# A change to a kernel

A Trainium2 kernel in raw Bass. Each change is traced through the code before it is run; then its result is given, and at the end why.

## The inputs

From the reference program:

~~~python
D_MODEL = 1024
BATCH = 1
SEQ = 512
DEPTH = 1
HEAD_DIM = 64
MOBA_HEADS = 8
MOBA_BLOCK = 256
MOBA_TOPK = 3
SWA_Q_HEADS = 8
SWA_KV_HEADS = 2
SWA_WINDOW = 128
N_REL_BUCKETS = 32
REL_MAX_DISTANCE = 2048
D_FF = 4 * D_MODEL
Q_CHUNK = 128
NORM_EPS = 1e-6
MOBA_WIDTH = MOBA_HEADS * HEAD_DIM
SWA_Q_WIDTH = SWA_Q_HEADS * HEAD_DIM
SWA_KV_WIDTH = SWA_KV_HEADS * HEAD_DIM
N_ATTN_HEADS = MOBA_HEADS + SWA_Q_HEADS
IN_WIDTH = 3 * MOBA_WIDTH + SWA_Q_WIDTH + 2 * SWA_KV_WIDTH + 2 * D_MODEL
kernel_name = "hybrid_moba_swa_gated_block"
_drawn_inputs = setup_inputs
def setup_inputs(seed: int = 0) -> dict:
    key = jax.random.key(seed)
    ks = jax.random.split(key, 20)
    f32 = jnp.float32
    nrm = lambda k, shape, s: jax.random.normal(k, shape, f32) * s
    return {
        "x": nrm(ks[0], (BATCH, SEQ, D_MODEL), 1.0),
        "rel_bias": nrm(ks[1], (N_REL_BUCKETS, N_ATTN_HEADS), 0.5),
        "g_mix": 1.0 + nrm(ks[2], (DEPTH, D_MODEL), 0.02),
        "w_in": nrm(ks[3], (DEPTH, D_MODEL, IN_WIDTH), D_MODEL ** -0.5),
        "b_gate": nrm(ks[4], (DEPTH, 2 * D_MODEL), 0.02),
        "q_norm_a": 1.0 + nrm(ks[5], (DEPTH, HEAD_DIM), 0.02),
        "k_norm_a": 1.0 + nrm(ks[6], (DEPTH, HEAD_DIM), 0.02),
        "q_norm_b": 1.0 + nrm(ks[7], (DEPTH, HEAD_DIM), 0.02),
        "k_norm_b": 1.0 + nrm(ks[8], (DEPTH, HEAD_DIM), 0.02),
        "sinks": nrm(ks[9], (DEPTH, SWA_Q_HEADS), 0.5),
        "w_branch_a": nrm(ks[10], (DEPTH, MOBA_WIDTH, D_MODEL), MOBA_WIDTH ** -0.5),
        "w_branch_b": nrm(ks[11], (DEPTH, SWA_Q_WIDTH, D_MODEL), SWA_Q_WIDTH ** -0.5),
        "w_out": nrm(ks[12], (DEPTH, D_MODEL, D_MODEL), D_MODEL ** -0.5),
        "g_ffn": 1.0 + nrm(ks[13], (DEPTH, D_MODEL), 0.02),
        "w_ff1": nrm(ks[14], (DEPTH, D_MODEL, D_FF), D_MODEL ** -0.5),
        "w_ff2": nrm(ks[15], (DEPTH, D_FF, D_MODEL), D_FF ** -0.5),
    }
def setup_inputs(seed=0):
    import zlib
    import numpy as np
    out = dict(_drawn_inputs(seed))
    spreads = {}
    factors = {'g_mix': 8.0,
     'b_gate': 8.0,
     'q_norm_a': 8.0,
     'k_norm_a': 8.0,
     'q_norm_b': 8.0,
     'k_norm_b': 8.0,
     'sinks': 29.841,
     'g_ffn': 8.669}
    for name, (base, spread) in spreads.items():
        noise = np.random.default_rng([zlib.crc32(name.encode()), seed]).standard_normal(out[name].shape)
        drawn = base * np.exp(spread * noise) if base else spread * noise
        out[name] = __import__('jax').numpy.asarray(drawn.astype(out[name].dtype))
    for name, factor in factors.items():
        out[name] = (out[name] * factor).astype(out[name].dtype)
    return out
~~~

## The kernel

This version passes the check below. Parts that the changes do not touch are left out, as marked.

~~~python
import numpy as np
import concourse.bass as bass
from concourse import mybir
from contextlib import ExitStack
D, S, HD, DFF = 1024, 512, 64, 4096
P = 128
KT = D // P
QT = S // P
NBUCKET, MAXDIST, WINDOW = 32, 2048, 128
EPS = 1e-6
MASK = -1e30
NH = 16
N_QKV, N_GATE, N_BRANCH, N_OUT = 18, 16, 8, 8
G_GATE = N_QKV
G_BRANCH = G_GATE + N_GATE
G_OUT = G_BRANCH + N_BRANCH
G_FF = G_OUT + N_OUT
CHUNKS = 4
PER_CHUNK = 16
N_SLABS = G_FF + CHUNKS * PER_CHUNK
LATE = G_BRANCH + 2
LOOP_FROM = LATE + 2
RAW, WS = 4, 2
FIRST = 2
WARM_UP = 10
QKV_KIND = ["k", "q", "q", "v", "q", "v", "q", "v"] + ["k", "q"] * 4 + ["v"] * 2
QKV_TILE = [0, 1, 2, 0, 3, 1, 4, 2] + [5, 9, 6, 10, 7, 11, 8, 12] + [3, 4]
FIRST_A = 8
Y_B, Y_A = 1, 9
C_MIX, C_FFN, C_BGATE, C_NORM, C_SINK, N_PAR = 0, 8, 16, 32, 36, 44
T_A, T_B, N_TAB = 0, 640, 1024
STEPS = 4 * NH // 2
def norm_column(slab):
    return C_NORM + (0 if slab < FIRST_A else 2) + (QKV_KIND[slab] == "q")
def build(nc, x_t, slabs, params, table, onehot, tab_dram, out):
    F32, R = mybir.dt.float32, mybir.dt.float32r
    ALU, ACT = mybir.AluOpType, mybir.ActivationFunctionType
    ctx = ExitStack()
    with ctx:
        def sb(name, shape, dt):
            return ctx.enter_context(nc.sbuf_tensor(name, shape, dt))
        def sem(name):
            return ctx.enter_context(nc.semaphore(name))
        w_raw = sb("w_raw", [P, RAW, D], F32)
        w_hi, w_lo = sb("w_hi", [P, WS, D], R), sb("w_lo", [P, WS, D], R)
        x_hi, x_lo = sb("x_hi", [P, KT, S], R), sb("x_lo", [P, KT, S], R)
        qk_hi, qk_lo = sb("qk_hi", [P, 13, S], R), sb("qk_lo", [P, 13, S], R)
        v_parts = sb("v_parts", [P, 5, QT, 4, HD], R)
        store = sb("store", [P, 16, S], F32)
        pt_hi, pt_lo = sb("pt_hi", [P, QT, S], R), sb("pt_lo", [P, QT, S], R)
        y_both = sb("y_both", [P, S], F32)
        probs = sb("probs", [P, 4, S], F32)
        bias_m = sb("bias_m", [P, 4, S], F32)
        r_all = sb("r_all", [P, S], F32)
        ident = sb("ident", [P, P], F32)
# ... lines 56 to 58 left out
        softmax = sb("softmax", [P, 3, 8], F32)
        neg, den, rec = (softmax[:, j, :] for j in range(3))
        bank = [ctx.enter_context(nc.psum_tensor(f"bank{i}", [P, 512], F32)) for i in range(8)]
# ... lines 62 to 74 left out
        tmp_a, tmp_b = probs[:, 0, :], probs[:, 1, :]
        arrived = [sem(f"slab_arrived{i}") for i in range(RAW)]
# ... lines 77 to 81 left out
        out_stored = sem("out_stored")
        const_ready, ident_ready = sem("const_ready"), sem("ident_ready")
        par_ready = sem("par_ready")
        w_hi_ready, w_lo_ready = sem("w_hi_ready"), sem("w_lo_ready")
        slab_done = sem("slab_done")
        acc_read = sem("acc_read")
# ... lines 88 to 100 left out
        scores_done, max_ready = sem("scores_done"), sem("max_ready")
# ... lines 102 to 110 left out
        x1_hi_ready, x1_lo_ready = sem("x1_hi_ready"), sem("x1_lo_ready")
        x1sq_ready, x1sum_ready = sem("x1sq_ready"), sem("x1sum_ready")
        ms2_done, ms2_ready, r2_ready = sem("ms2_done"), sem("ms2_ready"), sem("r2_ready")
        relu_ready, u_hi_ready, u_lo_ready = sem("relu_ready"), sem("u_hi_ready"), sem("u_lo_ready")
        scaled_ready, rest_sum_ready = sem("scaled_ready"), sem("rest_sum_ready")
        out_ready = sem("out_ready")
        half_done = sem("half_done")
        def qk_count(slab):
            return sum(kind != "v" for kind in QKV_KIND[:slab])
        def v_count(slab):
            return sum(kind == "v" for kind in QKV_KIND[:slab])
        def read(g):
            return g - N_QKV + 1
        def acc(g):
            return bank[(0, 1, 2, 6, 7)[g % 5]]
        def is_v(g):
            return QKV_KIND[g] == "v"
        N_QK, N_V = qk_count(N_QKV), v_count(N_QKV)
        def key_tiles(i, qt):
            return QT - 1 - qt, min(2, qt + 1) if i < 8 else qt + 1
        HEADS = [slice(0, HD), slice(HD, P)]
# ... lines 132 to 156 left out
        def y_part(i):
            return store[0:HD, 14 + i % 2, :] if i < NH - 4 else bias_m[0:HD, i % 2, :]
        HALF_TOKENS = [slice(0, S // 2), slice(S // 2, S)]
        def load_first(engine, g):
            engine.dma_start(w_raw[:, g, 0:FIRST * P], slabs[g][:, 0:FIRST * P]).then_inc(first_arrived[g], 16)
        def load_rest(engine, g):
            engine.dma_start(w_raw[:, g, FIRST * P:D], slabs[g][:, FIRST * P:D]).then_inc(arrived[g], 16)
        block = ctx.enter_context(nc.Block())
        @block.sync
        def _(sp):
# ... lines 167 to 189 left out
            for g in range(2, G_FF):
# ... lines 191 to 203 left out
                load_slab(g)
            with sp.Fori(0, CHUNKS) as c:
                for k in range(PER_CHUNK):
                    g = sp.snap(c * PER_CHUNK + (G_FF + k))
                    sp.wait_ge(w_lo_ready, c * PER_CHUNK + (G_FF + k - RAW))
                    sp.dma_start(w_raw[:, (G_FF + k) % RAW, :],
                                 slabs[bass.ds(g, 1)].rearrange("a p n -> (a p) n")
                                 ).then_inc(arrived[(G_FF + k) % RAW], 16)
            for n in range(KT - 1):
                sp.wait_ge(out_ready, n + 1)
                sp.dma_start(out[n], store[:, 8 + n, :]).then_inc(out_stored, 16)
            for h, part in enumerate(HALF_TOKENS):
                sp.wait_ge(out_ready, KT + h)
                sp.dma_start(out[KT - 1][:, part], store[:, 8 + KT - 1, part]).then_inc(out_stored, 16)
            sp.wait_ge(out_stored, 16 * (KT + 1))
        @block.gpsimd
        def _(pool):
# ... lines 221 to 224 left out
            def split_lo(g, count, lots=1):
                pool.wait_ge(w_hi_ready, count)
                pool.tensor_tensor(w_lo[:, g % WS, :], w_raw[:, g % RAW, :],
                                   w_hi[:, g % WS, :].bitcast(F32), ALU.subtract).then_inc(w_lo_ready, lots)
# ... lines 229 to 239 left out
            def y_lo(p):
                pool.wait_ge(y_hi_ready, p + 1)
                pool.tensor_tensor(qk_lo[:, y_tile(p), :], y_both[:, :], qk_hi[:, y_tile(p), :].bitcast(F32),
                                   ALU.subtract).then_inc(y_lo_ready, 1)
# ... lines 244 to 258 left out
            with pool.Fori(0, (N_SLABS - LOOP_FROM) // RAW) as c:
                for k in range(RAW):
                    split_lo(LOOP_FROM + k, c * RAW + (LOOP_FROM + k + 3))
        @block.scalar
        def _(act):
            def split_hi(g, c=None):
                at = 0 if c is None else c * PER_CHUNK
                act.wait_ge(arrived[g % RAW], 16 * (g // RAW + 1) + (0 if c is None else c * (16 * PER_CHUNK // RAW)))
                if g >= WS:
                    act.wait_ge(slab_done, at + (g - WS + 1))
                act.activation(w_hi[:, g % WS, :], w_raw[:, g % RAW, :], ACT.Copy).then_inc(w_hi_ready, 1)
            def hi_part(g, part, loaded):
                act.wait_ge(loaded, 16)
                act.activation(w_hi[:, g, part], w_raw[:, g, part], ACT.Copy).then_inc(w_hi_ready, 1)
# ... lines 273 to 399 left out
            for n in range(N_OUT):
# ... lines 401 to 404 left out
                if n >= 3:
                    act.wait_ge(x1sum_ready, n - 2)
                act.activation((tmp_a, tmp_b)[n % 2] if n else r_all[:, :], store[:, n, :],
                               ACT.Square).then_inc(x1sq_ready, 1)
            def up(j, c, last=False):
                g = G_FF + j
                at = c * PER_CHUNK
                act.wait_ge(slab_done, at + (g + 1))
                act.activation(tmp_a, bank[g % 2][:, :], ACT.Relu).then_inc(relu_ready, 1)
                if isinstance(c, int):
                    split_hi(g + 2 + c * PER_CHUNK)
                else:
                    split_hi(g + 2, c)
                act.wait_ge(acc_read, at + read(g))
                act.activation(x_hi[:, j, :], tmp_b, ACT.Copy).then_inc(u_hi_ready, 1)
            act.wait_ge(x1sum_ready, N_OUT - 1)
            with act.Fori(0, CHUNKS - 1) as c:
                for j in range(8):
                    up(j, c)
                for n in range(8):
                    split_hi(G_FF + 8 + n + 2, c)
            for j in range(8):
                up(j, CHUNKS - 1)
            for n in range(6):
                split_hi(N_SLABS - 8 + n + 2)
        @block.vector
        def _(dve):
# ... lines 432 to 581 left out
            def y_lo(p):
                dve.wait_ge(y_hi_ready, p + 1)
                dve.tensor_tensor(qk_lo[:, y_tile(p), :], y_both[:, :], qk_hi[:, y_tile(p), :].bitcast(F32),
                                  ALU.subtract).then_inc(y_lo_ready, 1)
# ... lines 586 to 623 left out
            for n in range(N_OUT):
# ... lines 625 to 629 left out
                dve.memset(store[:, 8 + n, :], 0.0)
# ... lines 631 to 635 left out
                if n:
                    dve.wait_ge(x1sq_ready, n + 1)
                    if n > 1:
                        dve.wait_ge(x1sum_ready, n - 1)
                    dve.tensor_tensor(r_all[:, :], r_all[:, :], (tmp_a, tmp_b)[n % 2],
                                      ALU.add).then_inc(x1sum_ready, 1)
            def up(j, c):
                g = G_FF + j
                dve.wait_ge(relu_ready, c * 8 + (j + 1))
                if j:
                    dve.wait_ge(u_lo_ready, c * 8 + j)
                dve.tensor_tensor(tmp_b, tmp_a, tmp_a, ALU.mult).then_inc(acc_read, 1)
                dve.wait_ge(u_hi_ready, c * 8 + (j + 1))
                dve.tensor_tensor(x_lo[:, j, :], tmp_b, x_hi[:, j, :].bitcast(F32),
                                  ALU.subtract).then_inc(u_lo_ready, 1)
            with dve.Fori(0, CHUNKS - 1) as c:
                for j in range(8):
                    up(j, c)
                for n in range(8):
                    g = G_FF + 8 + n
                    dve.wait_ge(slab_done, c * PER_CHUNK + (g + 1))
                    dve.tensor_tensor(store[:, 8 + n, :], bank[g % 2][:, :], store[:, 8 + n, :],
                                      ALU.add).then_inc(acc_read, 1)
            dve.wait_ge(ms2_done, 1)
            dve.tensor_scalar(r_all[:, :], bank[6][:, :], EPS, None, ALU.add).then_inc(ms2_ready, 1)
            dve.wait_ge(ms2_ready, 1)
            dve.reciprocal(r_all[:, :], r_all[:, :]).then_inc(r2_ready, 1)
            for j in range(8):
                up(j, CHUNKS - 1)
            for n in range(8):
                g = N_SLABS - 8 + n
                o = store[:, 8 + n, :]
                dve.wait_ge(r2_ready, 1)
                dve.tensor_tensor(o, o, r_all[:, :], ALU.mult).then_inc(scaled_ready, 1)
                dve.wait_ge(scaled_ready, n + 1)
                dve.tensor_tensor(o, o, store[:, n, :], ALU.add).then_inc(rest_sum_ready, 1)
                dve.wait_ge(rest_sum_ready, n + 1)
                for h, part in enumerate(HALF_TOKENS if n == 7 else [slice(0, S)]):
                    if n < 7 or h:
                        dve.wait_ge(slab_done, g + 1)
                    else:
                        dve.wait_ge(half_done, 1)
                    if n:
                        dve.wait_ge(out_ready, n)
                    dve.tensor_tensor(tmp_a[:, part], bank[2 if h else g % 2][:, part], r_all[:, part],
                                      ALU.mult).then_inc(acc_read, 1)
                    dve.wait_ge(acc_read, read(g) + h)
                    dve.tensor_tensor(o[:, part], tmp_a[:, part], o[:, part], ALU.add).then_inc(out_ready, 1)
        @block.tensor
        def _(pe):
            def products(out_, pairs, start, stop):
                last = None
                for a, (wh, wl, xh, xl) in enumerate(pairs):
                    first, end = start and a == 0, stop and a == len(pairs) - 1
                    pe.matmul(out_, wh, xh, start=first, stop=False)
                    pe.matmul(out_, wh, xl, start=False, stop=False)
                    last = pe.matmul(out_, wl, xh, start=False, stop=end)
                return last
            def weight(g, kt):
                c = slice(P * kt, P * kt + P)
                return w_hi[:, g % WS, c], w_lo[:, g % WS, c]
            def slab_part(g, acc, moving, kts, start=True, stop=True):
                return products(acc[:, :], [weight(g, kt) + moving(kt) for kt in kts], start, stop)
            def from_x(kt):
                return x_hi[:, kt, :], x_lo[:, kt, :]
# ... lines 701 to 737 left out
            def mean_square(total, out_):
                return pe.matmul(out_[:, :], ones[:, :].to_broadcast([P, P]), total, start=True, stop=True)
# ... lines 740 to 744 left out
            AFTER = {(3, 0): 0, (3, 2): 1, (3, 7): 2, (5, 3): 3}
# ... lines 746 to 891 left out
            def out_part(n, kts):
                g = G_OUT + n
                if kts[0] == 0:
                    pe.wait_ge(w_lo_ready, g)
                    if n >= 2:
                        pe.wait_ge(acc_read, read(g - 2))
                for kt in kts:
                    if n == 0:
                        pe.wait_ge(m_lo_ready, kt + 1)
                    last = slab_part(g, bank[5 + n % 2], from_x, [kt], kt == 0, kt == KT - 1)
                if kts[-1] == KT - 1:
                    last.then_inc(slab_done, 1)
            out_part(0, range(KT - 1))
# ... lines 905 to 907 left out
            for n in range(2, N_OUT):
                out_part(n, range(KT))
            def feed_forward(c, last_chunk=False):
                at = c * PER_CHUNK
                for j in range(8):
                    g = G_FF + j
                    pe.wait_ge(w_lo_ready, at + g)
                    pe.wait_ge(acc_read, at + read(g - 2))
                    for kt in range(KT):
                        if j == 0:
                            pe.wait_ge(x1_lo_ready, kt + 1)
                        last = slab_part(g, bank[g % 2], from_qk, [kt], kt == 0, kt == KT - 1)
                    last.then_inc(slab_done, 1)
                for n in range(8):
                    g = G_FF + 8 + n
                    pe.wait_ge(w_lo_ready, at + g)
                    pe.wait_ge(acc_read, at + read(g - 2))
                    if last_chunk and n == 7:
                        for part, b, done in zip(HALF_TOKENS, (g % 2, 2), (half_done, slab_done)):
                            last = products(bank[b][:, part], [weight(g, kt) + tuple(a[:, part] for a in from_x(kt))
                                                                   for kt in range(KT)], True, True)
                            last.then_inc(done, 1)
                        break
                    for kt in range(KT):
                        if n == 0:
                            pe.wait_ge(u_lo_ready, c * 8 + (kt + 1))
                        last = slab_part(g, bank[g % 2], from_x, [kt], kt == 0, kt == KT - 1)
                    last.then_inc(slab_done, 1)
            with pe.Fori(0, CHUNKS - 1) as c:
                feed_forward(c)
            pe.wait_ge(x1sum_ready, N_OUT - 1)
            mean_square(r_all[:, :], bank[6]).then_inc(ms2_done, 1)
            feed_forward(CHUNKS - 1, True)
# ... lines 941 to 949 left out
    for at, n, limit in ((T_A, T_B, S), (T_B, N_TAB - T_B, WINDOW)):
        d = np.arange(n) - (P - 1)
        row = np.where((d >= 0) & (d < limit), rel_bucket(d), NBUCKET)
        hot[row, at + np.arange(n)] = 1.0
    return hot
def as_slabs(w):
    n = w.shape[1] // P
    return w.reshape(KT, P, n, P).transpose(2, 1, 0, 3).reshape(n, P, D)
def kernel(**inputs):
# ... lines 959 to 964 left out
    at = np.cumsum([0, wa, wa, wa, wa, 2 * HD, 2 * HD, D])
# ... lines 966 to 974 left out
    ff1 = as_slabs(a["w_ff1"][0]).reshape(CHUNKS, 8, P, D)
    ff2 = np.stack([as_slabs(w) for w in a["w_ff2"][0].reshape(CHUNKS, D, D)])
    slabs = np.concatenate([as_slabs(w_qkv), as_slabs(w_branch), as_slabs(a["w_out"][0]),
                            np.concatenate([ff1, ff2], axis=1).reshape(CHUNKS * PER_CHUNK, P, D)])
    def columns(v):
        return v.reshape(-1, P).T
    def twice(v):
        return np.tile(v.reshape(-1, 1), (2, 1))
    params = np.concatenate(
        [columns(a["g_mix"]), columns(a["g_ffn"]), columns(a["b_gate"]), twice(a["k_norm_b"]),
         twice(a["q_norm_b"]), twice(a["k_norm_a"]), twice(a["q_norm_a"]),
         np.tile(a["sinks"].reshape(1, 8)[:, order_b], (P, 1))], axis=1)
# ... lines 987 to 994 left out
    aps = [nc.dram_tensor(k, v.shape, F32, kind="ExternalInput").ap() for k, v in arrays.items()]
    tab_dram = nc.dram_tensor("tab_dram", (NH, N_TAB), F32, kind="Internal").ap()
    out = nc.dram_tensor("out", (KT, P, S), F32, kind="ExternalOutput").ap()
    build(nc, *aps, tab_dram, out)
    r = run_bass_kernel_spmd(nc, [arrays], core_ids=[0])
    return r.results[0]["out"].reshape(D, S).T.reshape(1, S, D)
~~~

## The check

Each version is built for the chip and then run in the instruction-level simulator with its race detector on. The run must end, and the outputs must be finite and agree with the reference within bounds. A version can fail by a data race, a semaphore race, a deadlock, NaN or inf, wrong values, a read of memory that it has not written, or a refusal by the build. The simulator fills memory that was never written with NaN and refuses most reads of bytes that still belong to an earlier tile. The race detector takes semaphore waits and drains, with what follows from them, as order. Queue order serves between TensorE's matmuls and transposes, except in the row-tile case below; on another engine it does not order a compute instruction's write after an earlier compute instruction's read, whatever the distance. It also counts as data races, when nothing orders them, two engines on one PSUM bank and 32-partition quadrant, reads included; two matmuls from different row tiles of one tiling mode into one bank and quadrant; and two Pool instructions in which different Q7 cores both read or both write the same 16 partitions, the cores being counted from each operand's start partition. A wait on an engine's compute instruction covers its earlier compute instructions. Most reads of SBUF or PSUM bytes last written under another tensor's name are refused, padding included.

## Change 1, to the kernel above

~~~diff
--- before.py
+++ after.py
@@ -15,11 +15,12 @@
 G_BRANCH = G_GATE + N_GATE
 G_OUT = G_BRANCH + N_BRANCH
 G_FF = G_OUT + N_OUT
-CHUNKS = 4
-PER_CHUNK = 16
-N_SLABS = G_FF + CHUNKS * PER_CHUNK
+CHUNKS, TILES = 8, 4
+N_FF = CHUNKS * TILES
+G_DOWN = G_FF + N_FF
+N_SLABS = G_DOWN + N_FF
 LATE = G_BRANCH + 2
-LOOP_FROM = LATE + 2
+AHEAD = 7
 RAW, WS = 4, 2
 FIRST = 2
 WARM_UP = 10
@@ -29,6 +30,17 @@
 Y_B, Y_A = 1, 9
 C_MIX, C_FFN, C_BGATE, C_NORM, C_SINK, N_PAR = 0, 8, 16, 32, 36, 44
 T_A, T_B, N_TAB = 0, 640, 1024
+B11, B12, B21, B22 = range(4)
+PRODUCTS = 7
+X_BANK, Z_BANK, Y_BANK = 0, 2, 4
+BANK_OF = [X_BANK, Z_BANK, Y_BANK, X_BANK, Z_BANK, Y_BANK, Z_BANK]
+READ_LAST = [3, 6, 5, 0, 1, 2, 4]
+OPENS = (0, 1, 2)
+SUM_OF = [None, 1, 3, 0, 3, 1, 2]
+SLOT = [0, 1, 2, 3, 0, 1, 2]
+FREED_BY = [4, 5, 6, 3, 0, 1, 2]
+U_ORDER = [0, 4, 1, 2, 3, 5, 6]
+T_UNITS, B_UNITS = (1, 2, 4, 6), (0, 3, 5)
 STEPS = 4 * NH // 2
 def norm_column(slab):
     return C_NORM + (0 if slab < FIRST_A else 2) + (QKV_KIND[slab] == "q")
@@ -39,15 +51,22 @@
     with ctx:
         def sb(name, shape, dt):
             return ctx.enter_context(nc.sbuf_tensor(name, shape, dt))
+        def two(name, shape):
+            at = nc.sbuf_base
+            first = sb(name, shape, R)
+            return first, nc.alloc_sbuf_tensor_at(name + "_again", shape, F32, offset=at)
         def sem(name):
             return ctx.enter_context(nc.semaphore(name))
         w_raw = sb("w_raw", [P, RAW, D], F32)
         w_hi, w_lo = sb("w_hi", [P, WS, D], R), sb("w_lo", [P, WS, D], R)
-        x_hi, x_lo = sb("x_hi", [P, KT, S], R), sb("x_lo", [P, KT, S], R)
-        qk_hi, qk_lo = sb("qk_hi", [P, 13, S], R), sb("qk_lo", [P, 13, S], R)
+        x_hi, x_hi_again = two("x_hi", [P, KT, S])
+        x_lo, x_lo_again = two("x_lo", [P, KT, S])
+        qk_hi, qk_hi_again = two("qk_hi", [P, 13, S])
+        qk_lo, qk_lo_again = two("qk_lo", [P, 13, S])
         v_parts = sb("v_parts", [P, 5, QT, 4, HD], R)
         store = sb("store", [P, 16, S], F32)
-        pt_hi, pt_lo = sb("pt_hi", [P, QT, S], R), sb("pt_lo", [P, QT, S], R)
+        pt_hi = sb("pt_hi", [P, QT, S], R)
+        pt_lo, pt_lo_again = two("pt_lo", [P, QT, S])
         y_both = sb("y_both", [P, S], F32)
         probs = sb("probs", [P, 4, S], F32)
         bias_m = sb("bias_m", [P, 4, S], F32)
@@ -73,6 +92,28 @@
         hot = probs[0:NBUCKET + 1, 0:2, :].rearrange("p a n -> p (a n)")
         tabw = probs[0:NBUCKET + 1, 2, 0:NH]
         tmp_a, tmp_b = probs[:, 0, :], probs[:, 1, :]
+        def flat(block):
+            return block.rearrange("p a n -> p (a n)")
+        v_block = [v_parts[:, j, :, :, :].rearrange("p t a d -> p (t a d)") for j in range(5)]
+        raw_b = [flat(bias_m[:, 0:2, :]), flat(bias_m[:, 2:4, :]),
+                 flat(qk_hi_again[:, 8:10, :]), flat(qk_hi_again[:, 10:12, :])]
+        t_1, t_2 = flat(qk_lo_again[:, 8:10, :]), flat(qk_lo_again[:, 10:12, :])
+        unit_from = [raw_b[B11], t_2, t_1, raw_b[B21], raw_b[B12], raw_b[B22], t_2]
+        unit_hi = v_block[0:4]
+        unit_lo = [v_block[4], flat(pt_hi[:, 0:2, :]), flat(pt_hi[:, 2:4, :]), flat(pt_lo[:, 0:2, :])]
+        u_raw = probs
+        def u_block(row, part):
+            return u_raw[:, row:row + 3:2, S // 2 * part:S // 2 * (part + 1)]
+        def halves(tile):
+            return tile.rearrange("p (a n) -> p a n", a=2)
+        a11, a12, a21, a22 = u_block(0, 0), u_block(1, 0), u_block(0, 1), u_block(1, 1)
+        s_2, s_3 = halves(x_lo_again[:, 7, :]), halves(x_hi_again[:, 7, :])
+        s_4 = halves(y_both[:, :])
+        u_from = [a11, s_2, a21, a12, s_3, s_4, a22]
+        sums = [[store[:, 2 * j + m, :] for m in range(2)] for j in range(4)]
+        common = [pt_lo_again[:, 2 + m, :] for m in range(2)]
+        x1_rows = store[:, 8:16, :].rearrange("p (t a) n -> p t (a n)", a=2)
+        ms2, r2 = softmax[:, 0, 0:QT], softmax[:, 1, 0:QT]
         arrived = [sem(f"slab_arrived{i}") for i in range(RAW)]
         x_arrived = [sem(f"x_arrived{i}") for i in range(KT)]
         par_arrived = sem("par_arrived")
@@ -109,12 +150,16 @@
         m_hi_ready, m_lo_ready = sem("m_hi_ready"), sem("m_lo_ready")
         x2_arrived = [sem(f"x2_arrived{i}") for i in range(KT)]
         x1_hi_ready, x1_lo_ready = sem("x1_hi_ready"), sem("x1_lo_ready")
-        x1sq_ready, x1sum_ready = sem("x1sq_ready"), sem("x1sum_ready")
-        ms2_done, ms2_ready, r2_ready = sem("ms2_done"), sem("ms2_ready"), sem("r2_ready")
-        relu_ready, u_hi_ready, u_lo_ready = sem("relu_ready"), sem("u_hi_ready"), sem("u_lo_ready")
-        scaled_ready, rest_sum_ready = sem("scaled_ready"), sem("rest_sum_ready")
+        x1t_done, x1_rows_ready, zero_ready = sem("x1t_done"), sem("x1_rows_ready"), sem("zero_ready")
+        ms2_ready, r2_ready = sem("ms2_ready"), sem("r2_ready")
+        relu_ready, u_ready, s_ready = sem("relu_ready"), sem("u_ready"), sem("s_ready")
+        u_hi_ready, u_lo_ready = sem("u_hi_ready"), sem("u_lo_ready")
+        b_arrived = [sem(f"b_arrived{i}") for i in range(4)]
+        t_ready, t_lo_ready, b_lo_ready = sem("t_ready"), sem("t_lo_ready"), sem("b_lo_ready")
+        unit_hi_ready = sem("unit_hi_ready")
+        product_done, sum_read = sem("product_done"), sem("sum_read")
+        rest_sum_ready = sem("rest_sum_ready")
         out_ready = sem("out_ready")
-        half_done = sem("half_done")
         def qk_count(slab):
             return sum(kind != "v" for kind in QKV_KIND[:slab])
         def v_count(slab):
@@ -156,7 +201,20 @@
             return bank[2] if e else bank[7]
         def y_part(i):
             return store[0:HD, 14 + i % 2, :] if i < NH - 4 else bias_m[0:HD, i % 2, :]
-        HALF_TOKENS = [slice(0, S // 2), slice(S // 2, S)]
+        def unit_count(k, c):
+            return c * PRODUCTS + (k + 1)
+        def u_count(k, c):
+            return c * PRODUCTS + (U_ORDER.index(k) + 1)
+        def product_count(k, m, c):
+            return c * (2 * PRODUCTS) + (2 * PRODUCTS + 2 * k + m + 1)
+        def freed_count(k, c):
+            return product_count(FREED_BY[k], 1, c) - (2 * PRODUCTS if FREED_BY[k] >= k else 0)
+        def sum_at(k, m):
+            return common[m] if k == 0 else sums[SUM_OF[k]][m]
+        def tokens(j, m):
+            return m + 2 * (j // 2)
+        def x1_part(j, m):
+            return store[:, 8 + 2 * tokens(j, m) + j % 2, :]
         def load_first(engine, g):
             engine.dma_start(w_raw[:, g, 0:FIRST * P], slabs[g][:, 0:FIRST * P]).then_inc(first_arrived[g], 16)
         def load_rest(engine, g):
@@ -187,7 +245,14 @@
             load_rest(sp, 1)
             sp.dma_start(hot, onehot).then_inc(tab_arrived, 16)
             sp.dma_start(tabw[0:NBUCKET, :], table).then_inc(tab_arrived, 16)
-            for g in range(2, G_FF):
+            def load_down(b, src):
+                sp.dma_start(raw_b[b], src).then_inc(b_arrived[b], 16)
+            def slab_of(c, g):
+                if isinstance(c, int):
+                    return slabs[c * TILES + g]
+                at = sp.snap(c * TILES + g)
+                return slabs[bass.ds(at, 1)].rearrange("a p n -> (a p) n")
+            for g in range(2, G_FF + AHEAD):
                 if g == 16:
                     sp.wait_ge(tab_copied, 2)
                     sp.dma_start(tab_dram, tab).then_inc(tab_stored, 16)
@@ -201,21 +266,35 @@
                     n = g - G_BRANCH - 6
                     sp.wait_ge(acc_read, read(G_BRANCH + n))
                     sp.dma_start(store[:, n, :], x_t[n]).then_inc(x2_arrived[n], 16)
+                if G_OUT + 5 <= g < G_OUT + 9:
+                    if g == G_OUT + 5:
+                        sp.wait_ge(max_ready, 2 * STEPS)
+                        sp.wait_ge(slab_done, G_OUT)
+                    b = (B11, B12, B22, B21)[g - G_OUT - 5]
+                    load_down(b, slabs[G_DOWN + b])
                 load_slab(g)
-            with sp.Fori(0, CHUNKS) as c:
-                for k in range(PER_CHUNK):
-                    g = sp.snap(c * PER_CHUNK + (G_FF + k))
-                    sp.wait_ge(w_lo_ready, c * PER_CHUNK + (G_FF + k - RAW))
-                    sp.dma_start(w_raw[:, (G_FF + k) % RAW, :],
-                                 slabs[bass.ds(g, 1)].rearrange("a p n -> (a p) n")
-                                 ).then_inc(arrived[(G_FF + k) % RAW], 16)
-            for n in range(KT - 1):
+            def load_up(j, c):
+                src = slab_of(c, G_FF + j)
+                sp.wait_ge(w_lo_ready, c * TILES + (G_FF + j - RAW))
+                sp.dma_start(w_raw[:, (G_FF + j) % RAW, :], src).then_inc(arrived[(G_FF + j) % RAW], 16)
+            def reload(b, k, c):
+                src = slab_of(c, G_DOWN + TILES + b)
+                sp.wait_ge(product_done, product_count(k, 1, c))
+                load_down(b, src)
+            def loads(c, ups):
+                for j in ups:
+                    load_up(j, c)
+                reload(B11, 2, c)
+                reload(B12, 4, c)
+                reload(B22, 5, c)
+                reload(B21, 5, c)
+            with sp.Fori(0, CHUNKS - 2) as c:
+                loads(c, range(AHEAD, AHEAD + TILES))
+            loads(CHUNKS - 2, [AHEAD])
+            for n, (j, m) in enumerate((j, m) for j in (0, 3, 1, 2) for m in range(2)):
                 sp.wait_ge(out_ready, n + 1)
-                sp.dma_start(out[n], store[:, 8 + n, :]).then_inc(out_stored, 16)
-            for h, part in enumerate(HALF_TOKENS):
-                sp.wait_ge(out_ready, KT + h)
-                sp.dma_start(out[KT - 1][:, part], store[:, 8 + KT - 1, part]).then_inc(out_stored, 16)
-            sp.wait_ge(out_stored, 16 * (KT + 1))
+                sp.dma_start(out[tokens(j, m)][:, S * (j % 2):S * (j % 2 + 1)], sums[j][m]).then_inc(out_stored, 16)
+            sp.wait_ge(out_stored, 16 * 8)
         @block.gpsimd
         def _(pool):
             pool.memset(ident[:, :], 0.0).then_inc(ident_ready, 1)
@@ -256,16 +335,39 @@
                     y_lo(step // 4 - 2)
             split_lo(G_BRANCH + 1, G_BRANCH + 4)
             split_lo(LATE + 1, LATE + 4)
-            with pool.Fori(0, (N_SLABS - LOOP_FROM) // RAW) as c:
-                for k in range(RAW):
-                    split_lo(LOOP_FROM + k, c * RAW + (LOOP_FROM + k + 3))
+            for n in range(N_OUT):
+                split_lo(LATE + 2 + n, LATE + 5 + n)
+            def zero(n):
+                pool.wait_ge(x1t_done, n + 1)
+                pool.wait_ge(x1_lo_ready, n + 1)
+                pool.memset(store[:, n, :], 0.0).then_inc(zero_ready, 1)
+            for n in range(LATE + 2 + N_OUT, G_FF + 3):
+                split_lo(n, n + 3)
+                zero(n - LATE - 2 - N_OUT)
+            for n in range(G_FF + 3 - LATE - 2 - N_OUT, KT):
+                zero(n)
+            def up_lo(j, c):
+                split_lo(G_FF + j, c * TILES + (G_FF + j + 3))
+            def down_lo(k, c):
+                pool.wait_ge(unit_hi_ready, unit_count(k, c))
+                pool.tensor_tensor(unit_lo[SLOT[k]], unit_from[k], unit_hi[SLOT[k]].bitcast(F32),
+                                   ALU.subtract).then_inc(b_lo_ready, 1)
+            def chunk_lows(c, last=False):
+                down_lo(0, c)
+                up_lo(3, c)
+                down_lo(3, c)
+                for j in () if last else (4, 5, 6):
+                    up_lo(j, c)
+                down_lo(5, c)
+            with pool.Fori(0, CHUNKS - 1) as c:
+                chunk_lows(c)
+            chunk_lows(CHUNKS - 1, True)
         @block.scalar
         def _(act):
-            def split_hi(g, c=None):
-                at = 0 if c is None else c * PER_CHUNK
-                act.wait_ge(arrived[g % RAW], 16 * (g // RAW + 1) + (0 if c is None else c * (16 * PER_CHUNK // RAW)))
+            def split_hi(g, c=0):
+                act.wait_ge(arrived[g % RAW], 16 * (g // RAW + 1) + c * (16 * TILES // RAW))
                 if g >= WS:
-                    act.wait_ge(slab_done, at + (g - WS + 1))
+                    act.wait_ge(slab_done, c * TILES + (g - WS + 1))
                 act.activation(w_hi[:, g % WS, :], w_raw[:, g % RAW, :], ACT.Copy).then_inc(w_hi_ready, 1)
             def hi_part(g, part, loaded):
                 act.wait_ge(loaded, 16)
@@ -397,36 +499,78 @@
                     gate(n + 1)
                 act.wait_ge(m_ready, n + 1)
                 act.activation(x_hi[:, n, :], tmp_a, ACT.Copy).then_inc(m_hi_ready, 1)
+            def x1_rows_copy(n):
+                act.wait_ge(x1t_done, n + 1)
+                act.activation(x1_rows[:, :, P * n:P * n + P], bank[n % 5][:, :].rearrange("p (t n) -> p t n", t=QT),
+                               ACT.Copy).then_inc(x1_rows_ready, 1)
             for n in range(N_OUT):
                 act.wait_ge(acc_read, read(G_OUT + n))
                 act.activation(qk_hi[:, n, :], store[:, n, :], ACT.Copy,
                                scale=par[:, C_FFN + n:C_FFN + n + 1]).then_inc(x1_hi_ready, 1)
                 split_hi(G_OUT + n + 2)
-                if n >= 3:
-                    act.wait_ge(x1sum_ready, n - 2)
-                act.activation((tmp_a, tmp_b)[n % 2] if n else r_all[:, :], store[:, n, :],
-                               ACT.Square).then_inc(x1sq_ready, 1)
-            def up(j, c, last=False):
-                g = G_FF + j
-                at = c * PER_CHUNK
-                act.wait_ge(slab_done, at + (g + 1))
-                act.activation(tmp_a, bank[g % 2][:, :], ACT.Relu).then_inc(relu_ready, 1)
-                if isinstance(c, int):
-                    split_hi(g + 2 + c * PER_CHUNK)
+                if n:
+                    x1_rows_copy(n - 1)
+            def relu(j, c):
+                act.wait_ge(slab_done, c * TILES + (G_FF + j + 1))
+                act.activation(u_raw[:, j % TILES, :], bank[7 - j % 2][:, :], ACT.Relu).then_inc(relu_ready, 1)
+            def square(j, c):
+                act.wait_ge(relu_ready, c * TILES + (j + 1))
+                u = u_raw[:, j % TILES, :]
+                act.activation(u, u, ACT.Square).then_inc(u_ready, 1)
+            def down_hi(k, c):
+                if k in T_UNITS:
+                    act.wait_ge(t_ready, c * 4 + {1: 2, 2: 1, 4: 3, 6: 4}[k])
                 else:
-                    split_hi(g + 2, c)
-                act.wait_ge(acc_read, at + read(g))
-                act.activation(x_hi[:, j, :], tmp_b, ACT.Copy).then_inc(u_hi_ready, 1)
-            act.wait_ge(x1sum_ready, N_OUT - 1)
+                    act.wait_ge(b_arrived[{0: B11, 3: B21, 5: B22}[k]], c * 16 + 16)
+                act.wait_ge(product_done, freed_count(k, c))
+                act.activation(unit_hi[SLOT[k]], unit_from[k], ACT.Copy).then_inc(unit_hi_ready, 1)
+            def u_part_hi(k, c):
+                if k in (1, 2, 4, 5):
+                    act.wait_ge(s_ready, c * 4 + {4: 1, 2: 2, 1: 3, 5: 4}[k])
+                else:
+                    act.wait_ge(u_ready, c * TILES + (3 if k == 0 else 4))
+                act.activation(halves(x_hi[:, k, :]), u_from[k], ACT.Copy).then_inc(u_hi_ready, 1)
+            def chunk(c, last=False):
+                down_hi(0, c)
+                down_hi(1, c)
+                down_hi(2, c)
+                relu(1, c)
+                split_hi(G_FF + 3, c)
+                square(1, c)
+                down_hi(3, c)
+                relu(2, c)
+                if not last:
+                    split_hi(G_FF + 4, c)
+                square(2, c)
+                u_part_hi(0, c)
+                u_part_hi(4, c)
+                relu(3, c)
+                square(3, c)
+                for k in U_ORDER[2:]:
+                    u_part_hi(k, c)
+                if not last:
+                    split_hi(G_FF + 5, c)
+                    split_hi(G_FF + 6, c)
+                down_hi(4, c)
+                if not last:
+                    act.wait_ge(u_lo_ready, c * PRODUCTS + PRODUCTS)
+                    relu(4, c)
+                    square(4, c)
+                down_hi(5, c)
+                down_hi(6, c)
+            relu(0, 0)
+            split_hi(G_FF + 2)
+            square(0, 0)
+            x1_rows_copy(KT - 1)
+            act.wait_ge(x1_rows_ready, KT)
+            for t in range(QT):
+                if t:
+                    act.wait_ge(ms2_ready, t)
+                act.activation(flat(u_raw[:, 2:4, :]), x1_rows[:, t, :], ACT.Square,
+                               accum_out=ms2[:, t:t + 1]).then_inc(ms2_ready, 1)
             with act.Fori(0, CHUNKS - 1) as c:
-                for j in range(8):
-                    up(j, c)
-                for n in range(8):
-                    split_hi(G_FF + 8 + n + 2, c)
-            for j in range(8):
-                up(j, CHUNKS - 1)
-            for n in range(6):
-                split_hi(N_SLABS - 8 + n + 2)
+                chunk(c)
+            chunk(CHUNKS - 1, True)
         @block.vector
         def _(dve):
             dve.memset(ones[:, :], 1.0 / D).then_inc(const_ready, 1)
@@ -627,60 +771,114 @@
                 dve.wait_ge(x2_arrived[n], 16)
                 dve.tensor_tensor(store[:, n, :], bank[5 + n % 2][:, :], store[:, n, :],
                                   ALU.add).then_inc(acc_read, 1)
-                dve.memset(store[:, 8 + n, :], 0.0)
                 dve.wait_ge(x1_hi_ready, n + 1)
                 dve.scalar_tensor_tensor(out=qk_lo[:, n, :], in0=store[:, n, :],
                                          scalar=par[:, C_FFN + n:C_FFN + n + 1],
                                          in1=qk_hi[:, n, :].bitcast(F32), op0=ALU.mult,
                                          op1=ALU.subtract).then_inc(x1_lo_ready, 1)
-                if n:
-                    dve.wait_ge(x1sq_ready, n + 1)
-                    if n > 1:
-                        dve.wait_ge(x1sum_ready, n - 1)
-                    dve.tensor_tensor(r_all[:, :], r_all[:, :], (tmp_a, tmp_b)[n % 2],
-                                      ALU.add).then_inc(x1sum_ready, 1)
-            def up(j, c):
-                g = G_FF + j
-                dve.wait_ge(relu_ready, c * 8 + (j + 1))
-                if j:
-                    dve.wait_ge(u_lo_ready, c * 8 + j)
-                dve.tensor_tensor(tmp_b, tmp_a, tmp_a, ALU.mult).then_inc(acc_read, 1)
-                dve.wait_ge(u_hi_ready, c * 8 + (j + 1))
-                dve.tensor_tensor(x_lo[:, j, :], tmp_b, x_hi[:, j, :].bitcast(F32),
+            def weight_sums(c):
+                dve.wait_ge(b_arrived[B11], c * 16 + 16)
+                dve.wait_ge(b_arrived[B12], c * 16 + 16)
+                dve.tensor_tensor(t_1, raw_b[B12], raw_b[B11], ALU.subtract).then_inc(t_ready, 1)
+                dve.wait_ge(b_arrived[B22], c * 16 + 16)
+                dve.wait_ge(t_ready, c * 4 + 1)
+                dve.tensor_tensor(t_2, raw_b[B22], t_1, ALU.subtract).then_inc(t_ready, 1)
+                down_lo(1, c)
+                down_lo(2, c)
+                dve.tensor_tensor(raw_b[B12], raw_b[B22], raw_b[B12], ALU.subtract).then_inc(t_ready, 1)
+                dve.wait_ge(b_arrived[B21], c * 16 + 16)
+                dve.tensor_tensor(t_2, raw_b[B21], t_2, ALU.subtract).then_inc(t_ready, 1)
+            def down_lo(k, c):
+                dve.wait_ge(unit_hi_ready, unit_count(k, c))
+                dve.tensor_tensor(unit_lo[SLOT[k]], unit_from[k], unit_hi[SLOT[k]].bitcast(F32),
+                                  ALU.subtract).then_inc(t_lo_ready, 1)
+            def u_part_lo(k, c):
+                dve.wait_ge(u_hi_ready, u_count(k, c))
+                dve.tensor_tensor(halves(x_lo[:, k, :]), u_from[k], halves(x_hi[:, k, :]).bitcast(F32),
                                   ALU.subtract).then_inc(u_lo_ready, 1)
+            def u_sums(c):
+                dve.wait_ge(u_ready, c * TILES + 3)
+                dve.tensor_tensor(s_3, a11, a21, ALU.subtract).then_inc(s_ready, 1)
+                u_part_lo(0, c)
+                u_part_lo(4, c)
+                dve.wait_ge(u_ready, c * TILES + 4)
+                dve.tensor_tensor(a21, a21, a22, ALU.add).then_inc(s_ready, 1)
+                dve.wait_ge(s_ready, c * 4 + 2)
+                dve.tensor_tensor(s_2, a21, a11, ALU.subtract).then_inc(s_ready, 1)
+                dve.wait_ge(s_ready, c * 4 + 3)
+                dve.tensor_tensor(s_4, a12, s_2, ALU.subtract).then_inc(s_ready, 1)
+                for k in U_ORDER[2:]:
+                    u_part_lo(k, c)
+            def add_product(k, m, c):
+                dve.wait_ge(product_done, product_count(k, m, c))
+                if k == 4:
+                    dve.wait_ge(sum_read, product_count(2, m, c))
+                to = sum_at(k, m)
+                dve.tensor_tensor(to, bank[BANK_OF[k] + m][:, :], to, ALU.add).then_inc(sum_read, 1)
+            def add_products(c):
+                for k in range(PRODUCTS):
+                    for m in range(2):
+                        add_product(k, m, c)
+                        if (k, m) == (1, 0):
+                            down_lo(4, c)
+                        if (k, m) == (3, 0):
+                            down_lo(6, c)
+            dve.wait_ge(x1_rows_ready, KT)
+            dve.wait_ge(zero_ready, KT)
+            dve.memset(flat(pt_lo_again[:, 2:4, :]), 0.0).then_inc(sum_read, 2 * PRODUCTS)
+            dve.wait_ge(ms2_ready, QT)
+            dve.tensor_scalar(r2, ms2, 1.0 / D, EPS, ALU.mult, ALU.add).then_inc(r2_ready, 1)
+            dve.wait_ge(r2_ready, 1)
+            dve.reciprocal(r2, r2).then_inc(r2_ready, 1)
             with dve.Fori(0, CHUNKS - 1) as c:
-                for j in range(8):
-                    up(j, c)
-                for n in range(8):
-                    g = G_FF + 8 + n
-                    dve.wait_ge(slab_done, c * PER_CHUNK + (g + 1))
-                    dve.tensor_tensor(store[:, 8 + n, :], bank[g % 2][:, :], store[:, 8 + n, :],
-                                      ALU.add).then_inc(acc_read, 1)
-            dve.wait_ge(ms2_done, 1)
-            dve.tensor_scalar(r_all[:, :], bank[6][:, :], EPS, None, ALU.add).then_inc(ms2_ready, 1)
-            dve.wait_ge(ms2_ready, 1)
-            dve.reciprocal(r_all[:, :], r_all[:, :]).then_inc(r2_ready, 1)
-            for j in range(8):
-                up(j, CHUNKS - 1)
-            for n in range(8):
-                g = N_SLABS - 8 + n
-                o = store[:, 8 + n, :]
-                dve.wait_ge(r2_ready, 1)
-                dve.tensor_tensor(o, o, r_all[:, :], ALU.mult).then_inc(scaled_ready, 1)
-                dve.wait_ge(scaled_ready, n + 1)
-                dve.tensor_tensor(o, o, store[:, n, :], ALU.add).then_inc(rest_sum_ready, 1)
-                dve.wait_ge(rest_sum_ready, n + 1)
-                for h, part in enumerate(HALF_TOKENS if n == 7 else [slice(0, S)]):
-                    if n < 7 or h:
-                        dve.wait_ge(slab_done, g + 1)
-                    else:
-                        dve.wait_ge(half_done, 1)
-                    if n:
-                        dve.wait_ge(out_ready, n)
-                    dve.tensor_tensor(tmp_a[:, part], bank[2 if h else g % 2][:, part], r_all[:, part],
-                                      ALU.mult).then_inc(acc_read, 1)
-                    dve.wait_ge(acc_read, read(g) + h)
-                    dve.tensor_tensor(o[:, part], tmp_a[:, part], o[:, part], ALU.add).then_inc(out_ready, 1)
+                weight_sums(c)
+                u_sums(c)
+                add_products(c)
+            c = CHUNKS - 1
+            weight_sums(c)
+            dve.wait_ge(sum_read, product_count(0, -1, c))
+            dve.wait_ge(r2_ready, 2)
+            for j in range(4):
+                for m in range(2):
+                    t = tokens(j, m)
+                    dve.scalar_tensor_tensor(out=sums[j][m], in0=sums[j][m], scalar=r2[:, t:t + 1], in1=x1_part(j, m),
+                                             op0=ALU.mult, op1=ALU.add).then_inc(rest_sum_ready, 1)
+            u_sums(c)
+            def scaled_product(k, m, ready):
+                t = tokens(SUM_OF[k], m)
+                to = sum_at(k, m)
+                dve.wait_ge(product_done, product_count(k, m, c))
+                dve.scalar_tensor_tensor(out=to, in0=bank[BANK_OF[k] + m][:, :], scalar=r2[:, t:t + 1], in1=to,
+                                         op0=ALU.mult, op1=ALU.add).then_inc(ready, 1)
+            def scaled_common(j):
+                for m in range(2):
+                    t = tokens(j, m)
+                    dve.scalar_tensor_tensor(out=sums[j][m], in0=common[m], scalar=r2[:, t:t + 1], in1=sums[j][m],
+                                             op0=ALU.mult, op1=ALU.add).then_inc(rest_sum_ready, 1)
+            dve.wait_ge(rest_sum_ready, 8)
+            add_product(0, 0, c)
+            add_product(0, 1, c)
+            scaled_product(1, 0, sum_read)
+            down_lo(4, c)
+            scaled_product(1, 1, sum_read)
+            scaled_product(2, 0, sum_read)
+            scaled_product(2, 1, sum_read)
+            dve.wait_ge(sum_read, product_count(2, 1, c))
+            scaled_common(3)
+            scaled_product(3, 0, out_ready)
+            down_lo(6, c)
+            scaled_product(3, 1, out_ready)
+            scaled_common(1)
+            dve.wait_ge(rest_sum_ready, 10)
+            scaled_product(4, 0, out_ready)
+            scaled_product(4, 1, out_ready)
+            scaled_common(2)
+            dve.wait_ge(rest_sum_ready, 12)
+            scaled_product(5, 0, out_ready)
+            scaled_product(5, 1, out_ready)
+            dve.wait_ge(rest_sum_ready, 14)
+            scaled_product(6, 0, out_ready)
+            scaled_product(6, 1, out_ready)
         @block.tensor
         def _(pe):
             def products(out_, pairs, start, stop):
@@ -901,43 +1099,67 @@
                     last = slab_part(g, bank[5 + n % 2], from_x, [kt], kt == 0, kt == KT - 1)
                 if kts[-1] == KT - 1:
                     last.then_inc(slab_done, 1)
+            def x1_transpose(n):
+                pe.wait_ge(acc_read, read(G_OUT + n))
+                if n >= 5:
+                    pe.wait_ge(x1_rows_ready, n - 4)
+                for t in range(QT):
+                    last = pe.transpose(bank[n % 5][:, P * t:P * t + P], store[:, n, P * t:P * t + P], ident[:, :])
+                    if (n, t) == (N_OUT - 2, 0):
+                        last.then_inc(product_done, 2 * PRODUCTS)
+                last.then_inc(x1t_done, 1)
             out_part(0, range(KT - 1))
             out_part(1, [0, 1])
             out_part(0, [KT - 1])
             out_part(1, range(2, KT))
+            x1_transpose(0)
             for n in range(2, N_OUT):
                 out_part(n, range(KT))
-            def feed_forward(c, last_chunk=False):
-                at = c * PER_CHUNK
-                for j in range(8):
-                    g = G_FF + j
-                    pe.wait_ge(w_lo_ready, at + g)
-                    pe.wait_ge(acc_read, at + read(g - 2))
-                    for kt in range(KT):
-                        if j == 0:
-                            pe.wait_ge(x1_lo_ready, kt + 1)
-                        last = slab_part(g, bank[g % 2], from_qk, [kt], kt == 0, kt == KT - 1)
-                    last.then_inc(slab_done, 1)
-                for n in range(8):
-                    g = G_FF + 8 + n
-                    pe.wait_ge(w_lo_ready, at + g)
-                    pe.wait_ge(acc_read, at + read(g - 2))
-                    if last_chunk and n == 7:
-                        for part, b, done in zip(HALF_TOKENS, (g % 2, 2), (half_done, slab_done)):
-                            last = products(bank[b][:, part], [weight(g, kt) + tuple(a[:, part] for a in from_x(kt))
-                                                                   for kt in range(KT)], True, True)
-                            last.then_inc(done, 1)
-                        break
-                    for kt in range(KT):
-                        if n == 0:
-                            pe.wait_ge(u_lo_ready, c * 8 + (kt + 1))
-                        last = slab_part(g, bank[g % 2], from_x, [kt], kt == 0, kt == KT - 1)
-                    last.then_inc(slab_done, 1)
+                x1_transpose(n - 1)
+            def up(j, c):
+                g = G_FF + j
+                pe.wait_ge(w_lo_ready, c * TILES + g)
+                if j >= 2:
+                    pe.wait_ge(relu_ready, c * TILES + (j - 1))
+                slab_part(g, bank[7 - j % 2], from_qk, range(KT)).then_inc(slab_done, 1)
+            def product(k, c, final=False):
+                if k in T_UNITS:
+                    pe.wait_ge(t_lo_ready, c * 4 + (T_UNITS.index(k) + 1))
+                else:
+                    pe.wait_ge(b_lo_ready, c * 3 + (B_UNITS.index(k) + 1))
+                pe.wait_ge(u_lo_ready, u_count(k, c))
+                high, low = (halves(of[SLOT[k]]) for of in (unit_hi, unit_lo))
+                for m in range(2):
+                    back = READ_LAST[k]
+                    if final and k == 6:
+                        pe.wait_ge(out_ready, 3 + m)
+                    else:
+                        pe.wait_ge(sum_read, product_count(back, m, c) - (2 * PRODUCTS if back >= k else 0))
+                    out_ = bank[BANK_OF[k] + m][:, :]
+                    for p in range(2):
+                        at = slice(S // 2 * p + P * m, S // 2 * p + P * m + P)
+                        u_high, u_low = x_hi[:, k, at], x_lo[:, k, at]
+                        pe.matmul(out_, u_high, high[:, p, :], start=(k in OPENS and p == 0), stop=False,
+                                  skip_group_check=True)
+                        pe.matmul(out_, u_high, low[:, p, :], start=False, stop=False, skip_group_check=True)
+                        last = pe.matmul(out_, u_low, high[:, p, :], start=False, stop=(p == 1),
+                                         skip_group_check=True)
+                    last.then_inc(product_done, 1)
+            pe.wait_ge(w_lo_ready, G_FF)
+            for kt in range(KT):
+                pe.wait_ge(x1_lo_ready, kt + 1)
+                last = slab_part(G_FF, bank[7], from_qk, [kt], kt == 0, kt == KT - 1)
+            last.then_inc(slab_done, 1)
+            x1_transpose(N_OUT - 1)
             with pe.Fori(0, CHUNKS - 1) as c:
-                feed_forward(c)
-            pe.wait_ge(x1sum_ready, N_OUT - 1)
-            mean_square(r_all[:, :], bank[6]).then_inc(ms2_done, 1)
-            feed_forward(CHUNKS - 1, True)
+                for j in range(1, TILES + 1):
+                    up(j, c)
+                for k in range(PRODUCTS):
+                    product(k, c)
+            for j in range(1, TILES):
+                up(j, CHUNKS - 1)
+            for k in range(PRODUCTS):
+                product(k, CHUNKS - 1, True)
 def rel_bucket(n):
     n = np.maximum(n, 0)
     exact = NBUCKET // 2
@@ -972,10 +1194,10 @@
                             va[:, 2], va[:, 3], ga, gb], axis=1)
     branch_b = a["w_branch_b"][0].reshape(8, HD, D)[order_b].reshape(wa, D)
     w_branch = np.concatenate([branch_b, a["w_branch_a"][0]], axis=0)
-    ff1 = as_slabs(a["w_ff1"][0]).reshape(CHUNKS, 8, P, D)
-    ff2 = np.stack([as_slabs(w) for w in a["w_ff2"][0].reshape(CHUNKS, D, D)])
+    half = D // 2
+    down = a["w_ff2"][0].reshape(CHUNKS, 2, 2, P, 2, half).transpose(0, 2, 4, 3, 1, 5).reshape(N_FF, P, D)
     slabs = np.concatenate([as_slabs(w_qkv), as_slabs(w_branch), as_slabs(a["w_out"][0]),
-                            np.concatenate([ff1, ff2], axis=1).reshape(CHUNKS * PER_CHUNK, P, D)])
+                            as_slabs(a["w_ff1"][0]), down])
     def columns(v):
         return v.reshape(-1, P).T
     def twice(v):
@@ -994,7 +1216,7 @@
     F32 = mybir.dt.float32
     aps = [nc.dram_tensor(k, v.shape, F32, kind="ExternalInput").ap() for k, v in arrays.items()]
     tab_dram = nc.dram_tensor("tab_dram", (NH, N_TAB), F32, kind="Internal").ap()
-    out = nc.dram_tensor("out", (KT, P, S), F32, kind="ExternalOutput").ap()
+    out = nc.dram_tensor("out", (QT, P, D), F32, kind="ExternalOutput").ap()
     build(nc, *aps, tab_dram, out)
     r = run_bass_kernel_spmd(nc, [arrays], core_ids=[0])
-    return r.results[0]["out"].reshape(D, S).T.reshape(1, S, D)
+    return r.results[0]["out"].reshape(1, S, D)
~~~

### Trace

1. The hunks, in order.
- Constants: 8 chunks of 4 up tiles, G_FF=50, G_DOWN=82, N_SLABS=114, plus the seven-product tables.
- `two` makes F32 twins of x_hi, x_lo, qk_hi, qk_lo and pt_lo.
- Views: raw_b, t_1, t_2, unit_hi/lo, u_raw, s_2..s_4, sums, common, x1_rows, ms2 and r2.
- Semaphores: t_ready, t_lo_ready, b_lo_ready, unit_hi_ready, product_done, sum_read and others; count helpers.
- SP: b_arrived loads, up loads, reloads, eight output stores.
- Pool: split_lo unrolled, `zero`, chunk lows.
- ACT: x1_rows_copy, relu, square, unit and u highs, sums of squares.
- DVE: weight_sums, u_sums, add_products, scaled tail.
- PE: x1_transpose on banks 0 to 4, up on banks 6 and 7, products on banks 0 to 5.
- Host: down blocks and token-major output.

2. Is the algebra right? The units are B11, T2=B22-T1, T1=B12-B11, B21, T3=B22-B12, B22 and B21-T2. The stationary sides are a11, S2, S1 (written over a21), a12, S3, S4 and a22. Bank X holds P1, then P1+a12·B21, which is C11. Z holds S2·T2, then adds S3·T3, then a22·(B21-T2). Y holds S1·T1, then adds S4·B22. With SUM_OF, sums[1] gets S2T2+S1T1+S4B22, sums[2] gets all of Z, and sums[3] gets S1T1+S2T2+S3T3. `common` adds P1 to the three. This is Winograd's form. The host transpose (0,2,4,3,1,5) puts tiles 0 and 2 in the first half, matching `row:row+3:2`. It closes.

3. Are the PSUM groups right? Only k=0,1,2 with p=0 use start=True. The Trainium skill on PSUM says start clears has_written for the bank in the written quadrants, and later matmuls without start add where the bit is set. X, Z and Y occupy separate bank pairs, so k=3..6 add to kept sums. Closed.

4. Are PSUM banks reused safely? PE waits on READ_LAST: k=0,c=0 needs product_count(3,0,0)-14 = 21-14 = 7. The memset gives sum_read 14 after `dve.wait_ge(x1_rows_ready, KT)`, so the copies from banks 0 to 4 are finished. At c=3, k=4,m=0 waits 14·3+14+2+1=59, the read of k=1. In the last chunk k=6 waits out_ready 3+m, the reads of k=4. For up, j=4 in bank 7 waits relu_ready 4c+3, which is relu(2). Closed.

5. Do slabs and loads line up? SP loads G_FF+0..6 first; the loop with c=0..5 loads j=7..10, giving 7..30, and the last call gives 31. ACT splits +3..+6 per chunk: 3..6 at c=0, 15..18 at c=3, and only 31 in chunk 7. `arrived` grows by 16 per chunk, as RAW=TILES=4. Load 10 waits for the low part of slab 6, which needs up(4), and that comes before the products. No cycle appears.

6. Could the first down loads overwrite live data? They wait `slab_done, G_OUT`, 42, so every branch slab is multiplied; bias_m and qk_hi 8..11 are then dead as far as the printed lines show. The meaning of `max_ready, 2 * STEPS` depends partly on lines left out. The twin names are written before they are read: raw_b by DMA, t_1 and t_2 by DVE, common by memset.

7. x1_rows: each copy of transpose n writes 128 columns in four token pairs. `zero(n)` waits both x1t_done and x1_lo_ready n+1, covering the PE, ACT and DVE reads of store[n]. Zeroing is interleaved after split_lo(46+n) for n=0 to 6, with zero(7) right behind zero(6), and transpose n needs only slabs up to G_OUT+n+1 (for n=7, slab 50). Closed.

8. Are u_raw rows safe? relu(2,0) writes row 2 after the sums of squares wrote rows 2 and 3. Between them square(1,0) waits relu_ready 2, from an ACT instruction after those writes. relu(4,c) waits u_lo_ready 7c+7, past all DVE reads. In u_sums, the write of a21 follows the DVE read in s_3; `u_part_lo(4, c)` waits for ACT's u_part_hi(4), which waited s_ready 4c+1, so that read is covered.

9. Now weight_sums at c=0. T1 gives t_ready 1, waited before T2. T2 gives t_ready 2. `down_lo(1, c)` waits unit_hi_ready 2 and then reads `unit_from[1]`, which is t_2, incrementing t_lo_ready. `down_lo(2, c)` waits unit_hi_ready 3 and reads t_1. T3 writes raw_b[B12]. DVE then waits b_arrived[B21] 16 and issues `dve.tensor_tensor(t_2, raw_b[B21], t_2, ALU.subtract)`, which writes t_2.

10. What orders the DVE read of t_2 in down_lo(1) before that write? Candidate one is unit_hi_ready 3. It comes from ACT's down_hi(2), which waits t_ready 1 and product_done 14+12+1+1-14=14 (product 6, m=1, less 14). ACT waits nothing on t_lo_ready there, so it says nothing about down_lo(1). Candidate two is b_arrived[B21] 16, a DMA that waited max_ready, acc_read, slab_done and w_lo_ready, among others, none of which comes from down_lo(1). No other wait stands between. t_lo_ready is waited only by PE, in the products of `T_UNITS`, and no result of this chunk's products returns to DVE before the write.

11. Does queue order serve? The check says that outside TensorE it does not order a write after an earlier read, whatever the distance. T3 standing between is therefore no help. The old code guards the same pattern: `dve.wait_ge(u_lo_ready, c * 8 + j)` stands before tmp_b is rewritten. The new code has no t_lo_ready wait on DVE.

12. Do later chunks repeat it? At c=3, unit_hi_ready 24 comes from down_hi(2,3), which waits product_done for k=6 of chunk 2; B21's reload waits product 5 of chunk 2. Neither follows down_lo(1,3). At c=7 the same function runs. The gap exists on every trip. ACT's own read of t_2 in down_hi(1) is covered by unit_hi_ready.

13. The remaining reuse: unit slots follow FREED_BY, for instance k=4 waits product 0 of its own chunk. x_hi rows are rewritten after down_hi(0..2) have waited products 4, 5 and 6 of the previous chunk. raw_b[B12] is rewritten by T3 after T1's read, covered by `dve.wait_ge(t_ready, c * 4 + 1)`. In the tail, rest_sum_ready 10, 12 and 14 come before the dependent updates. These close.

14. Weighing: arithmetic, banks and slab counts hold. The aliasing call and accum_out are builder matters that nothing printed contradicts. One fault is present on every schedule: the T4 write of t_2 against down_lo(1)'s DVE read of it, first met in chunk 0, before any product is finished. The forecast is a data race in SBUF.

Verdict before the run: it fails with a data race (chance of passing: 12 in 100).

### Result

The version passed the check. It also gave the right result on a Trainium2 chip.

## Why change 1 passed

A near version deadlocked:

~~~text
DeadlockException: Deadlock detected!
simulate(): machine quiescent with 19 timeline(s) still parked — deadlock:
  Core 0: DVE waits for PE, PE waits for DVE.
  The program has branches, so an instruction said to be still to come may never run.
  Core 0: DVE is stuck at I-2769 (TensorTensor, kernel.py:817): product_done (Sem201) is 27 and must be >= 28. PE I-5228 (Matmult, kernel.py:1145) adds 1 on each pass of its loop, and PE is stuck in that loop at I-5368; 27 more instructions would add to it.
  Core 0: PE is stuck at 
~~~

From that version to this one:

~~~diff
--- before.py
+++ after.py
@@ -1123,5 +1123,5 @@
                     pe.wait_ge(relu_ready, c * TILES + (j - 1))
                 slab_part(g, bank[7 - j % 2], from_qk, range(KT)).then_inc(slab_done, 1)
-            def product(k, c, last=False):
+            def product(k, c, final=False):
                 if k in T_UNITS:
                     pe.wait_ge(t_lo_ready, c * 4 + (T_UNITS.index(k) + 1))
@@ -1132,5 +1132,5 @@
                 for m in range(2):
                     back = READ_LAST[k]
-                    if last and k == 6:
+                    if final and k == 6:
                         pe.wait_ge(out_ready, 3 + m)
                     else:
~~~

The place where the near version broke is PE's wait before product 6. Banks 2 and 3 hold product 4, then product 6. In the last chunk product 4 is read by `scaled_product(4, 0, out_ready)` and its m=1 twin, so `sum_read` stops at 118 while the ordinary wait would need 121 and 122. `if final and k == 6:` waits for `out_ready` 3 and 4 instead, exactly those two reads.

The near version named that parameter `last`, and the same function assigns `last = pe.matmul(...)`. In chunk 0 it is False at k=6, m=0. At m=1 it holds an instruction, which tests as true (were it false, the rename would change nothing in the loop's chunks), so PE waits for `out_ready` 4, which only DVE's tail raises. DVE needs `product_count(6, 1, 0)` = 28, and the message shows 27. PE's own line is cut off, but the rename is the only difference between the versions and it removes the deadlock; its only effect is on which wait this branch chooses. Renaming both uses to `final` keeps the flag intact. The rule comes from the code: assigning to a parameter replaces it.

The `t_2` rewrite has no ordering wait in the printed lines. Why the checker accepted it is not established. The Trainium skill calls VectorE strict FIFO and warns of stale read-after-write, a different hazard; the chip's result was right.

The trace in hindsight. The forecast was wrong. Steps 9 to 12 rested everything on `dve.tensor_tensor(t_2, raw_b[B21], t_2, ALU.subtract)` after `down_lo(1, c)`. A recount again finds no wait between them, and the stated checker rule points to a race, yet none was reported. What step 14 assumed is that this missing wait makes the report certain on every schedule; the printed code does not show why it was not reported.

Step 4 reached the right line, "In the last chunk k=6 waits out_ready 3+m", but did not ask what happens in loop chunks, where the flag must stay False although `last` is assigned in the same function. The names `final` and `last` show that it does. It also did not count that `sum_read` ends at 118, which is why the special wait is needed.

Step 7 says "four token pairs"; each copy writes 128 columns for each of four token tiles.

To carry over. When a kernel helper takes a flag that selects a different wait, check that no assignment in its body reuses the flag's name, and follow that wait on the second inner trip of a non-final chunk as well as in the last.
